# A change to a kernel

A Trainium2 kernel in raw Bass. Each change is traced through the code before it is run; then its result is given, and at the end why.

## The inputs

From the reference program:

~~~python
D_MODEL = 1024
BATCH = 1
SEQ = 2048
DEPTH = 1
DEC_BATCH = 8
DEC_SEQ = 4
PAST_LEN = 16384
PAGE_SIZE = 128
D_MIX = D_MODEL
CONV_CH = D_MIX // 2
CONV_WIDTH = 31
CONV_GROUPS = 4
MLSTM_HEADS = 4
MLSTM_WIDTH = D_MIX - CONV_CH
MLSTM_HEAD_DIM = MLSTM_WIDTH // MLSTM_HEADS
MLSTM_CHUNK = 64
D_FF = ((8 * D_MODEL // 3 + 127) // 128) * 128
FFN_CONV_WIDTH = 3
PLE_DIM = 256
EPS = 1e-6
OFF_Q = 2 * CONV_CH
OFF_K = OFF_Q + MLSTM_WIDTH
OFF_V = OFF_K + MLSTM_WIDTH
OFF_O = OFF_V + MLSTM_WIDTH
OFF_I = OFF_O + MLSTM_WIDTH
OFF_F = OFF_I + MLSTM_HEADS
IN_COLS = OFF_F + MLSTM_HEADS
kernel_name = "hymba_conformer_mlstm_convffn_step"
_drawn_inputs = setup_inputs
def setup_inputs(seed: int = 0) -> dict:
    key = jax.random.key(seed)
    ks = jax.random.split(key, 32)
    nrm = jax.random.normal
    f32 = jnp.float32
    def gain(kk, n):
        return 1.0 + 0.05 * nrm(kk, (DEPTH, n), f32)
    return {
        "x_prompt": nrm(ks[0], (BATCH, SEQ, D_MODEL), f32),
        "x_sample": nrm(ks[1], (DEC_BATCH, DEC_SEQ, D_MODEL), f32),
        "p_prompt": nrm(ks[2], (DEPTH, BATCH, SEQ, PLE_DIM), f32),
        "p_sample": nrm(ks[3], (DEPTH, DEC_BATCH, DEC_SEQ, PLE_DIM), f32),
        "state_conv_mix": 0.5 * nrm(ks[4], (DEPTH, DEC_BATCH, CONV_WIDTH - 1, CONV_CH), f32),
        "state_mlstm_C": 0.3 * nrm(ks[5], (DEPTH, DEC_BATCH, MLSTM_HEADS, MLSTM_HEAD_DIM, MLSTM_HEAD_DIM), f32),
        "state_mlstm_n": 0.5 * jnp.abs(nrm(ks[6], (DEPTH, DEC_BATCH, MLSTM_HEADS, MLSTM_HEAD_DIM), f32)),
        "state_mlstm_m": nrm(ks[7], (DEPTH, DEC_BATCH, MLSTM_HEADS), f32),
        "state_conv_ffn": nrm(ks[8], (DEPTH, DEC_BATCH, FFN_CONV_WIDTH - 1, 2 * D_FF), f32),
        "g_mix_pre": gain(ks[9], D_MODEL),
        "w_in": nrm(ks[10], (DEPTH, D_MODEL, IN_COLS), f32) * D_MODEL ** -0.5,
        "b_igate": 0.1 * nrm(ks[11], (DEPTH, MLSTM_HEADS), f32),
        "b_fgate": 3.0 + 0.5 * nrm(ks[12], (DEPTH, MLSTM_HEADS), f32),
        "w_conv_mix": nrm(ks[13], (DEPTH, CONV_WIDTH, CONV_CH), f32) * CONV_WIDTH ** -0.5,
        "b_conv_mix": 0.02 * nrm(ks[14], (DEPTH, CONV_CH), f32),
        "g_conv_norm": gain(ks[15], CONV_CH),
        "b_conv_norm": 0.02 * nrm(ks[16], (DEPTH, CONV_CH), f32),
        "g_mlstm_norm": gain(ks[17], MLSTM_WIDTH),
        "w_out": nrm(ks[18], (DEPTH, D_MIX, D_MODEL), f32) * D_MIX ** -0.5,
        "g_mix_post": gain(ks[19], D_MODEL),
        "g_ffn_pre": gain(ks[20], D_MODEL),
        "w_up": nrm(ks[21], (DEPTH, D_MODEL, 2 * D_FF), f32) * D_MODEL ** -0.5,
        "w_conv_ffn": nrm(ks[22], (DEPTH, FFN_CONV_WIDTH, 2 * D_FF), f32) * FFN_CONV_WIDTH ** -0.5,
        "b_conv_ffn": 0.02 * nrm(ks[23], (DEPTH, 2 * D_FF), f32),
        "w_down": nrm(ks[24], (DEPTH, D_FF, D_MODEL), f32) * D_FF ** -0.5,
        "g_ffn_post": gain(ks[25], D_MODEL),
        "g_ple": gain(ks[26], D_MODEL),
        "w_ple": nrm(ks[27], (DEPTH, PLE_DIM, D_MODEL), f32) * PLE_DIM ** -0.5,
        "w_ple_gate": nrm(ks[28], (DEPTH, D_MODEL, D_MODEL), f32) * D_MODEL ** -0.5,
    }
def setup_inputs(seed=0):
    import zlib
    import numpy as np
    out = dict(_drawn_inputs(seed))
    spreads = {}
    factors = {'b_conv_mix': 2.679, 'b_conv_norm': 4.698, 'b_conv_ffn': 3.649, 'g_ple': 23.189}
    for name, (base, spread) in spreads.items():
        noise = np.random.default_rng([zlib.crc32(name.encode()), seed]).standard_normal(out[name].shape)
        drawn = base * np.exp(spread * noise) if base else spread * noise
        out[name] = jnp.asarray(drawn.astype(out[name].dtype))
    for name, factor in factors.items():
        out[name] = (out[name] * factor).astype(out[name].dtype)
    return out
~~~

## The kernel

This version passes the check below. Parts that the changes do not touch are left out, as marked.

~~~python
from contextlib import ExitStack
import numpy as np
import concourse.bass as bass
from concourse import mybir
ALU = mybir.AluOpType
ACT = mybir.ActivationFunctionType
F32 = mybir.dt.float32
F32R = mybir.dt.float32r
BF16 = mybir.dt.bfloat16
P = 128
D = 1024
KD = D // P
SEQ, DEC_B, DEC_S = 2048, 8, 4
SAMP = DEC_B * DEC_S
TOK = SEQ + SAMP
NBLK = 5
T = TOK // NBLK
TP = T - SAMP
NCH = 4
# ... lines 20 to 23 left out
CT = 4
H = 4
# ... lines 26 to 30 left out
E1 = P + 1
GROUPS = 108
UNITS = 108
FRONT = 12
# ... lines 35 to 43 left out
        self.g_upa = G_EARLY + (0 if last else EARLY)
# ... lines 45 to 54 left out
AT = {last: Places(last) for last in (False, True)}
# ... lines 56 to 79 left out
def product_order(last):
    out = []
    for g in range(FRONT, AT[last].g_fin + len(FIN)):
# ... lines 83 to 86 left out
        elif g not in (AT[last].g_dna + 1, AT[last].g_dnb + 1):
# ... lines 88 to 99 left out
SPLIT_UNITS = [u for u in range(FRONT + UNITS)
# ... lines 101 to 109 left out
def source_of(u, last, mid=False):
    if u < FRONT:
        return W_EARLY + u
    if mid and G_OUT <= u < G_EARLY + TAIL:
        return W_EARLY + u - G_OUT if u < G_OUT + TAIL else u - FRONT - TAIL
    if u < G_EARLY:
        return u - FRONT
    if last:
        return u - FRONT if u < AT[True].u_fin else fin_row(u - AT[True].u_fin)
    if u < G_EARLY + EARLY:
        return W_EARLY + u - G_EARLY
    if u < AT[False].u_next:
        return u - FRONT - EARLY
# ... lines 123 to 130 left out
for _name, _n in (("g_mix_pre", 8), ("g_mix_post", 8), ("g_ffn_pre", 8), ("g_ffn_post", 8), ("g_ple", 8),
                  ("b_conv_mix", 4), ("g_conv_norm", 4), ("b_conv_norm", 4), ("g_mlstm_norm", 4),
                  ("b_conv_ffn", 2 * FT), ("w_conv_mix", CT * CW), ("w_conv_ffn", 3 * 2 * FT)):
# ... lines 134 to 136 left out
MIX = [("g", 12), ("g", 13), ("rows", 0), ("g", 14), ("A", 0), ("g", 15), ("B", 0), ("g", 16), ("C", 0),
       ("T1", 0), ("g", 17), ("A", 1), ("g", 18), ("root", 0), ("B", 1), ("g", 19), ("C", 1), ("T2", 0), ("g", 20),
       ("A", 2), ("g", 21), ("B", 2), ("g", 22), ("C", 2), ("g", 23), ("A", 3), ("half", 0), ("root", 1),
       ("B", 3), ("half", 1), ("C", 3), ("T2", 1), ("more", 0), ("T2", 2), ("more", 1)]
MIX_MID = MIX[:MIX.index(("half", 0))] + [
    ("root", 1), ("early", 0), ("B", 3), ("C", 3), ("root", 2), ("early", 1), ("T2", 1), ("half", 0), ("T2", 2),
    ("half", 1)]
MIX_FIRST = [("g", 12), ("g", 13), ("rows", 0), ("g", 14), ("A", 0), ("conv", 0), ("g", 15), ("B", 0), ("conv", 1),
             ("g", 16), ("C", 0), ("g", 17), ("A", 1), ("conv", 2), ("g", 18), ("B", 1),
             ("conv", 3), ("g", 19), ("C", 1), ("conv", 4),
# ... lines 147 to 154 stand in the diff
TAPS_BANK = [(c, k) for n in range(5) for c, k in ((0, 16 + n), (2, 2 * n), (1, 16 + n), (2, 2 * n + 1))] + [(0, 21), (2, 10)]
BANK_END = {0: 21, 1: 20, 2: 10}
TAPS_FIRST = [(c, k) for n in range(10)
              for c, k in ((0, 22 + n), (2, 11 + 2 * n), (3, (3 * n + 1) // 2), (1, 21 + n), (2, 12 + 2 * n), (3, (3 * n + 3) // 2))
              if k < CW and not (c == 3 and n % 2 and k == (3 * n + 3) // 2)]
# ... lines 160 to 166 left out
    def __init__(self, sem, per, ring=0, unit=1):
        self.sem, self.per, self.ring, self.unit = sem, per, ring, unit
    def done(self, blk, k):
        return blk * (self.per * self.unit) + (self.ring + k) * self.unit
    def free(self, blk, j):
        return blk * (self.per * self.unit) + (j + 1) * self.unit
def hymba_layer(nc, t):
    ctx = ExitStack()
    with ctx:
        def sb(name, shape, dt=F32):
            return ctx.enter_context(nc.sbuf_tensor(name, shape, dt))
# ... lines 178 to 192 left out
        a_ext = sb("a_ext", [P, CT, CW - 1 + T])
        a_dec = sb("a_dec", [P, CT, DEC_B, CW - 1 + DEC_S])
        cv = sb("cv", [P, CT, T])
# ... lines 196 to 198 left out
        c_carry = sb("c_carry", [P, H, E1])
# ... lines 200 to 210 left out
        v1 = out_room[:, 0:5 * E1].rearrange("p (c e) -> p c e", e=E1)
        k_tok = out_room[:, 5 * E1:5 * E1 + 5 * P].rearrange("p (c e) -> p c e", e=P)
        q_dec = out_room[:, 5 * (E1 + P):5 * (E1 + P) + DEC_B * (SAMP + DEC_S)]
        mixf = out_room[:, 4 * T:8 * T].rearrange("p (c t) -> p c t", c=4)
        conv_tok = f_room[:, 16 * T:16 * T + CT * 4 * P].rearrange("p (c n e) -> p c n e", c=CT, e=P)
        diag = f_room[:, 0:(CW - PRODUCTS_FROM) * P].rearrange("p (k e) -> p k e", e=P)
        w_raw_room = w_raw[:, :, :].rearrange("p r e -> p (r e)")
        wv_dec_a = w_raw_room[:, DEC_B * E1:(DEC_B + 6) * E1].rearrange("p (b e) -> p b e", e=E1)
        k_dec = w_raw_room[0:SAMP, (DEC_B + 6) * E1:(DEC_B + 6) * E1 + P]
        a_in_dec = w_raw_room[0:SAMP, (DEC_B + 6) * E1 + P:(DEC_B + 6) * E1 + P + SAMP]
        wv_dec_b = mix_room[:, 1680 + DEC_B * E1:1680 + (DEC_B + 2) * E1].rearrange("p (b e) -> p b e", e=E1)
        sq = temp_room[:, 0:4 * T].rearrange("p (r t) -> p r t", r=4)
        hf = temp_room[:, 4 * T:8 * T].rearrange("p (r t) -> p r t", r=4)
        h_tok = temp_room[:, 0:H * 5 * E1].rearrange("p (h c e) -> p h c e", h=H, e=E1)
        wexp = temp_room[:, H * 5 * E1:H * 5 * E1 + T]
        ext = temp_room[:, 0:4 * 434].rearrange("p (r s t) -> p r s t", r=2, s=2)
        wv = mix_room[:, 0:4 * E1].rearrange("p (c e) -> p c e", e=E1)
        c_st = mix_room[:, 516:516 + 4 * E1].rearrange("p (c e) -> p c e", e=E1)
        inter = mix_room[:, 1032:1032 + 5 * E1].rearrange("p (c e) -> p c e", e=E1)
        c_homes = (mix_room[:, 1680:1680 + DEC_B * E1], rows[:, 0:4, :].rearrange("p r t -> p (r t)")[:, 0:DEC_B * E1],
                   w_raw_room[:, 0:DEC_B * E1], f_room[:, 16 * T:16 * T + DEC_B * E1])
        c_dec = [home.rearrange("p (b e) -> p b e", e=E1) for home in c_homes]
# ... lines 233 to 255 left out
        winter = small[:, 32:52].rearrange("p (c h) -> p c h", h=H)
# ... lines 257 to 274 left out
        m0, m1, m2, m3, m4, m5 = (ctx.enter_context(nc.psum_tensor(f"m{i}", [P, 512], F32)) for i in range(6))
# ... lines 276 to 318 left out
        s_ln = signal("s_ln", 8)
# ... lines 320 to 338 left out
        s_inter = signal("s_inter", 4)
# ... lines 340 to 343 left out
        s_decq = signal("s_decq", 0)
        s_dec = signal("s_dec", 0)
        s_decint = signal("s_decint", 0)
# ... lines 347 to 367 left out
        def pieces_of(batch, last):
            size, tiles = LL if batch and last else LC, [i % 4 for i in BATCHES[batch]]
            return ([(i, n, size) for i in tiles for n in range(NCH)]
                    + ([(i, 4, SAMP) for i in tiles] if batch and last else []))
        def piece(batch, i, n, size):
            return h_tok[0:size, i, n, 0:P] if batch else conv_tok[0:size, i, n, :]
# ... lines 374 to 378 left out
        def _(sp):
# ... lines 380 to 402 left out
            def used(blk, last, u):
                back = UNITS if u < FRONT else 0
# ... lines 405 to 444 left out
            for u in range(FRONT, FRONT + RING):
                kept(UNITS + u)
                load_next(0, u)
            with sp.Fori(1, NBLK - 1) as blk:
                for u in range(FRONT + RING, FRONT + UNITS):
                    load_split(blk, False, u, mid=True)
                for u in range(FRONT, FRONT + RING):
                    load_next(blk, u)
            last_blk, at_last = NBLK - 1, AT[True]
            def final(dst, src):
# ... lines 455 to 461 stand in the diff
                elif u == at_last.g_upa + 6:
                    sp.wait_ge(s_cst.sem, s_cst.done(last_blk, H))
                    final(t["c_p"], c_carry[:, :, :])
                    sp.wait_ge(s_row.sem, s_row.done(last_blk, 1))
                    final(t["m_out"], m_row[:, 1:T + 1])
                elif u == at_last.u_fin:
# ... lines 468 to 489 left out
        def _(pe):
# ... lines 491 to 497 left out
            def group(blk, last, g, act, ready=None, part=None, then=None):
# ... lines 499 to 502 left out
                    for n in range(*(part or (0, len(blocks)))):
# ... lines 504 to 516 left out
                        elif not last and g in (2 * FRONT - 1, G_EARLY + EARLY - 1):
                            ins.then_inc(s_hread.sem, 1)
                        if then and n in then:
                            then[n]()
# ... lines 521 to 536 left out
            def next_total(blk):
                pe.wait_ge(s_mixf.sem, s_mixf.done(blk, CT))
# ... lines 539 to 545 left out
            def gates(then=None):
                    for k in range(KD):
# ... lines 548 to 551 left out
                        if then and k in then:
                            then[k]()
# ... lines 554 to 564 left out
            for i in range(FRONT):
# ... lines 566 to 570 left out
            def program(blk, last, mid=False):
# ... lines 572 to 575 left out
                def row_columns():
# ... lines 577 to 580 left out
                    if last:
                        ins = nc.tensor.transpose(m0[0:SAMP, 384:480], stack[0:96, TP:T], ident[0:96, 0:96])
                    ins.then_inc(s_rowT.sem, 1)
                def conv_to_tokens(c):
                    if first and c == 0:
                        pe.wait_ge(s_conv.sem, s_conv.done(blk, CT))
# ... lines 587 to 593 left out
                def conv_products(taps):
                    pe.wait_ge(s_gluuse.sem, s_gluuse.done(0, CT))
                    pe.wait_ge(s_diag.sem, taps[-1] + 1 - PRODUCTS_FROM)
                    for k in taps:
                        ins = mm(m5[:, 0:T], diag[:, k - PRODUCTS_FROM, :], a_ext[:, DIAGONAL, k:k + T],
                                 start=k == PRODUCTS_FROM, stop=k == CW - 1)
                    if taps[-1] == CW - 1:
                        ins.then_inc(s_convp.sem, 1)
# ... lines 602 to 607 stand in the diff
                        pe.wait_ge(s_mixf.sem, s_mixf.done(blk, CT + 1))
                    elif i and bank is m5:
                        pe.wait_ge(s_mixf.sem, s_mixf.done(blk, i))
                    for n in range(NCH):
                        if i < CT:
# ... lines 613 to 617 left out
                    if i >= CT and last:
                        ins = nc.tensor.transpose(bank[:, TP:T], h_tok[0:SAMP, i - 4, 4, 0:P], ident[0:SAMP, 0:SAMP])
                    ins.then_inc(s_t2.sem, 1)
                def head_a(i):
                    q, k, v = (qkv[:, i % 2, n, :] for n in range(3))
                    if i:
                        pe.wait_ge(s_cuse.sem, s_cuse.done(blk, i))
                        if last:
                            pe.wait_ge(s_cnew.sem, i)
                    else:
                        pe.wait_ge(s_col.sem, s_col.done(blk, 1))
                        pe.wait_ge(s_pieces.sem, s_pieces.done(blk, 1))
                    mm(m0[:, 0:T], sel_b[:, i, :], mask_b[:, int(last), :], start=True, stop=True)
                    pe.wait_ge(s_evac.sem, s_evac.done(blk, 12 + 3 * i + 3))
                    if first and i == 0:
                        pe.wait_ge(s_taps.sem, len(BANK_END))
                    for c in range(NCH):
                        at = slice(c * L, (c + 1) * L)
                        ins = mm(m1[0:L, at], k[:, at], q[:, at], start=True, stop=True)
                    if last:
                        ins = mm(m4[0:SAMP, 2 * P:2 * P + SAMP], k[:, TP:T], q[:, TP:T], start=True, stop=True)
                    ins.then_inc(s_a.sem, 1)
                    for dst, src in ((m2, k), (m3, v)):
                        for c in range(NCH):
                            ins = nc.tensor.transpose(dst[0:L, c * P:(c + 1) * P], src[:, c * L:(c + 1) * L], ident[:, :])
                    if last:
                        for n, src in enumerate((k, v)):
                            ins = nc.tensor.transpose(m4[0:SAMP, n * P:(n + 1) * P], src[:, TP:T], ident[:, :])
                    ins.then_inc(s_tkv.sem, 1)
                def head_b(i):
                    pe.wait_ge(s_ktok.sem, s_ktok.done(blk, i + 1))
                    pe.wait_ge(s_pm.sem, s_pm.done(blk, i + 1))
                    for c in range(3):
                        mm(m2[:, c * E1:(c + 1) * E1], k_tok[0:L, c, :], wv[0:L, c, :], start=True, stop=True)
# ... lines 652 to 655 left out
                    mm(m3[:, 0:E1], k_tok[0:L, 3, :], wv[0:L, 3, :], start=True, stop=True).then_inc(s_kv.sem, 1)
                def head_c(i):
                    q = qkv[:, i % 2, 0, :]
                    pe.wait_ge(s_cst.sem, s_cst.done(blk, i + 1))
                    if last:
                        pe.wait_ge(s_vdec.sem, i + 1)
                    for c in range(NCH):
                        at = slice(c * L, (c + 1) * L)
                        intra = m0[0:L, c * E1:(c + 1) * E1] if c < 3 else m1[0:L, 0:E1]
                        inter_ps = m4[0:L, c * E1:(c + 1) * E1] if c < 3 else m1[0:L, E1:2 * E1]
                        state = c_st[:, c, :]
                        mm(intra, wexp[0:L, at], v1[0:L, c, :], start=True, stop=True)
                        ins = mm(inter_ps, q[:, at], state, start=True, stop=True)
                    ins.then_inc(s_c.sem, 1)
                def head_decode(i):
# ... lines 671 to 673 left out
                    mm(m1[0:SAMP, 0:E1], wexp[0:SAMP, TP:T], v1[0:SAMP, 4, :], start=True, stop=True)
                    for b in range(DEC_B):
                        ins = mm(m1[0:SAMP, E1:2 * E1], q_dec[:, b * SAMP:(b + 1) * SAMP], c_dec[i][:, b, :],
                                 start=(b == 0), stop=(b == DEC_B - 1))
                    ins.then_inc(s_decq.sem, 1)
                def decode_state(i):
                    for dst, values in ((m0, wv_dec_a[0:SAMP, 0:3, :]), (m2, wv_dec_a[0:SAMP, 3:6, :]),
                                        (m3 if i < H - 1 else m1, wv_dec_b[0:SAMP, :, :])):
                        ins = mm(dst[:, 0:values.shape[1] * E1], k_dec, values, start=True, stop=True)
# ... lines 683 to 692 left out
                turns = TURNS_FIRST if first else TURNS_LAST if last else TURNS
                for what, i in MIX_MID if mid else MIX_FIRST if first else MIX_LAST:
                    if what == "conv":
                        conv_products(PRODUCTS_CONV[i])
                    elif what == "g":
                        turn = {turns["T1"]: conv_to_tokens, turns["T2"]: mix_to_features}.get(i)
                        then = {}
                        if turn:
                            for c in range(CT):
                                late = last or first and i == turns["T2"]
# ... lines 703 to 708 stand in the diff
                            then[0] = lambda: norm_spread(blk, n_next, bank=m5)
                        group(blk, last, i, h, then=then)
                    elif what == "early":
                        group(blk, last, early_at(i, mid), h, None if i else wait_h(m_next), None,
                              {1: lambda: head_c(H - 1)} if i else {5: lambda: head_b(H - 1)})
                    elif mid and what == "half":
                        group(blk, last, out_at(i, mid), f, None if i else wait_mix, (0, KD - 1),
                              {0: lambda: mix_to_features(KD - 1)} if i else None)
                    elif mid and (what in ("B", "C") and i == H - 1 or (what, i) == ("T2", 2)):
                        continue
                    elif what == "half":
                        group(blk, last, G_OUT + i, f, wait_mix if i == 0 else None, (0, CT))
                    elif what == "more":
                        group(blk, last, G_OUT + i, f, wait_mix if i == 0 else None, (CT, KD - 1))
                    elif what == "rows":
                        row_columns()
# ... lines 725 to 736 stand in the diff
                    elif what == "C":
                        head_c(i)
                def spread_of(n):
                    return lambda: norm_spread(blk, n)
# ... lines 741 to 744 left out
                for i in range(KD):
                    then = None
                    if first and i == 2:
                        then = {5: lambda: norm_total(blk, n_next, sums=m5)}
                    elif first and i == 3:
                        then = {2: lambda: norm_spread(blk, n_next, bank=m2)}
                    group(blk, last, out_at(i, mid), f, wait_mix if i == 0 else None, (KD - 1, KD) if i < 2 else None, then)
# ... lines 752 to 756 left out
                else:
                    then = {0: {3: total_of(n_mix), 5: spread_of(n_mix)}, 4: {4: total_of(n_ffn)}, 5: {1: spread_of(n_ffn)}}
                    if mid:
                        then = {0: {3: total_of(n_mix), 5: spread_of(n_mix)}, 4: {1: total_of(n_ffn), 6: spread_of(n_ffn)}}
                    for i in range(TAIL if mid else 0, EARLY):
                        group(blk, last, early_at(i, mid), h, wait_h(m_next) if i == 0 else None, None,
                              then.get(i - TAIL if mid else i))
                for half, (up, down) in enumerate(((at.g_upa, at.g_dna), (at.g_upb, at.g_dnb))):
                    if half == 0:
                        two_groups(blk, last, up, h, wait_h(m_ffn))
                        if last:
                            group(blk, last, up + 2, h, then={2: total_of(n_ffn), 5: spread_of(n_ffn)})
# ... lines 769 to 778 left out
                if not last:
                    then = {0: {4: total_of(n_post), 6: spread_of(n_post)}}
                    for i in range(LATE):
                        group(blk, last, at.g_next + i, h, wait_h(m_again) if i == 0 else None, None, then.get(i))
                    gates(None if first else {5: total_of(n_ple)})
                pe.wait_ge(s_plo.sem, s_plo.done(blk, 1))
                for n, (kind, i) in enumerate(FIN):
# ... lines 786 to 797 left out
                    elif i == 2 and last:
                        group(blk, last, at.g_fin + n, f, then={2: total_of(n_ple), 5: spread_of(n_ple)})
# ... lines 800 to 804 left out
        def _(act):
# ... lines 806 to 809 left out
            def high_part(u):
                r = SPLIT_NTH[u]
                for part, cols in enumerate(raw_parts):
# ... lines 813 to 815 left out
                    fn(w[:, u % RING, 0, cols], w_raw[:, r % RAW, cols], ACT.Copy).then_inc(s_hi.sem, 1)
# ... lines 817 to 830 left out
            def root(blk, n, sums=m4, total=None):
                act.wait_ge(s_total.sem, s_total.done(blk, total))
                fn(std[0:LC, :], sums[0:LC, 0:NCH], ACT.Sqrt, bias=eps[0:LC, :], scale=1.0 / D).then_inc(s_std.sem, 1)
            def high_h(blk, nth, m, i, dst, src):
                if nth is not None:
                    act.wait_ge(s_hf.sem, s_hf.done(blk, 8 * nth + i + 1))
                fn(dst[:, i, 0, :], src, ACT.Copy).then_inc(s_hhi.sem, 1)
            def front_group(blk, nth, i, split):
                g = i if not nth else early_at(i, 0 < blk) if i < EARLY else AT[False].g_next + i - EARLY
                src, c = projected(blk, g), i // 2
                if i < EARLY:
                    if i % 2 == 0:
                        act.wait_ge(s_gluuse.sem, s_gluuse.free(blk, 4 * nth + c))
                        fn(glu_v[:, c % 2, :], src, ACT.Copy).then_inc(s_evac.sem, 1)
# ... lines 845 to 849 left out
            def diagonals(taps):
                for k in taps:
                    at = VEC["w_conv_mix"] + DIAGONAL * CW + k
                    fn(diag[:, k - PRODUCTS_FROM, :], ident[:, :], ACT.Copy, scale=vecs[:, at:at + 1]).then_inc(s_diag.sem, 1)
            def gate_rows(blk, nth):
# ... lines 855 to 861 left out
                fn(row_t, row_t, ACT.Exp, scale=-1.0).then_inc(s_astep.sem, 1)
# ... lines 863 to 880 left out
            fn(wg[:, 0, :, :], w_gates[:, :, 0:GATES], ACT.Copy).then_inc(s_gate_hi.sem, 1)
# ... lines 882 to 885 left out
            for i in range(EARLY, FRONT):
                front_group(0, 0, i, True)
            act.wait_ge(s_states.sem, 16 * len(state_homes))
            def program(blk, last, split=False):
# ... lines 890 to 895 left out
                def mix_group(g):
                    i, n = divmod(g - 12, 3)
                    src = projected(blk, g)
                    fn(qkv[:, i % 2, n, :], src, ACT.Copy,
                       scale=float(P) ** -0.5 if n == 0 else 1.0).then_inc(s_evac.sem, 1)
                    split_next(blk, split, g)
                def columns():
                    act.wait_ge(s_rowT.sem, s_rowT.done(blk, 1))
                    for n, rows_n in ((NCH, L), (1, SAMP)) if last else ((NCH, L),):
                        c0 = 0 if n == NCH else NCH
                        src = m0[0:rows_n, c0 * 96:(c0 + n) * 96].rearrange("p (c r) -> p c r", r=96)
                        fn(wcol[0:rows_n, c0:c0 + n, :], src[:, :, 0:H], ACT.Copy)
                        fn(winter[0:rows_n, c0:c0 + n, :], src[:, :, 32:32 + H], ACT.Exp)
                        fn(enm[0:rows_n, c0:c0 + n, :], src[:, :, 64:64 + H], ACT.Exp)
                    if last:
                        fn(decay_row[:, 4:12], stack[32:32 + H, TP + DEC_S - 1:T:DEC_S], ACT.Exp)
                    fn(decay_row[:, 0:4], stack[32:32 + H, L - 1:NCH * L:L], ACT.Exp).then_inc(s_col.sem, 1)
                def conv_tokens():
                    for c in range(CT):
# ... lines 915 to 920 stand in the diff
                    fn(ln_std[0:LC, 0:n], ln_mv[0:LC, 0:n, 1], ACT.Sqrt, bias=eps[0:LC, :]).then_inc(s_lnstd.sem, 1)
                def shifted(batch, tiles):
                    act.wait_ge(s_lnshift.sem, (2 if last else 0) + batch + 1)
                    for k, (tile, n, size) in enumerate(pieces_of(batch, last)):
# ... lines 925 to 930 stand in the diff
                def load_state(i):
                    act.dma_start(c_dec[i], t["c_dec"][i]).then_inc(s_cin[i].sem, 16)
                def store_state(i):
                    act.wait_ge(s_cnew.sem, i + 1)
                    act.dma_start(t["c_s"][i], c_dec[i]).then_inc(s_cout[i].sem, 16)
                def conv_features():
                    for c in range(CT):
                        act.wait_ge(s_t2.sem, s_t2.done(blk, c + 1))
                        gain, bias = VEC["g_conv_norm"] + c, VEC["b_conv_norm"] + c
                        fn(mixf[:, c, :], m5[:, 0:T], ACT.Silu, bias=vecs[:, bias:bias + 1],
                           scale=vecs[:, gain:gain + 1]).then_inc(s_mixf.sem, 1)
                        high_mix(c)
                def high_mix(i):
                    act.wait_ge(s_mixf.sem, s_mixf.done(blk, i + 1))
                    fn(f[:, i, 0, :], mixf[:, i % 4, :], ACT.Copy).then_inc(s_mixhi.sem, 1)
                def head_a(i):
                    act.wait_ge(s_a.sem, s_a.done(blk, i + 1))
                    for c in range(NCH):
                        at = slice(c * L, (c + 1) * L)
                        ins = fn(wexp[0:L, at], m0[0:L, at], ACT.Exp, bias=wcol[0:L, c, i:i + 1])
                    ins.then_inc(s_wexp.sem, 1)
                    act.wait_ge(s_tkv.sem, s_tkv.done(blk, i + 1))
                    fn(k_tok[0:L, 0:NCH, :], m2[0:L, 0:NCH * P].rearrange("p (c e) -> p c e", e=P),
                       ACT.Copy).then_inc(s_ktok.sem, 1)
                    if last:
                        fn(wexp[0:SAMP, TP:T], m0[0:SAMP, TP:T], ACT.Exp, bias=wcol[0:SAMP, 4, i:i + 1])
                        fn(k_dec, m4[0:SAMP, 0:P], ACT.Copy)
                        fn(a_in_dec, m4[0:SAMP, 2 * P:2 * P + SAMP], ACT.Copy)
                        fn(v1[0:SAMP, 4, 0:P], m4[0:SAMP, P:2 * P], ACT.Copy).then_inc(s_vdec.sem, 1)
                        if i:
                            store_state(i - 1)
                def head_c(i):
                    act.wait_ge(s_c.sem, s_c.done(blk, i + 1))
                    for c in range(NCH):
                        src = m4[0:L, c * E1:(c + 1) * E1] if c < 3 else m1[0:L, E1:2 * E1]
                        ins = fn(inter[0:L, c, :], src, ACT.Copy, scale=winter[0:L, c, i:i + 1])
                    ins.then_inc(s_inter.sem, 1)
                    if i == H - 1 and split:
                        act.dma_start(x_next_b, t["x"][blk + 1, :, 4:8]).then_inc(s_xnb.sem, 16)
                    if last:
# ... lines 971 to 980 stand in the diff
                            act.wait_ge(s_xna.sem, s_xna.done(blk, 2))
                        elif k == 4:
                            act.wait_ge(s_xnb.sem, s_xnb.done(blk, 2))
                        act.wait_ge(s_squse.sem, s_squse.free(blk, 8 * n_next + k + 1))
                        fn(sq_next[k % 3], x_next(k, True), ACT.Square).then_inc(s_sq.sem, 1)
                def next_high(tiles):
                    for k in tiles:
                        if k < KD - 1:
                            act.wait_ge(s_hread.sem, s_hread.done(blk, k + 1))
                        else:
                            act.wait_ge(s_proj.sem, s_proj.done(blk, 2 * FRONT))
                        high_h(blk, hf_next, m_next, k, h, x_next(k, True))
                for what, i in MIX_MID if mid else MIX_FIRST if split else MIX_LAST:
                    if what == "g":
# ... lines 995 to 1004 left out
                    elif what == "rows":
# ... lines 1006 to 1014 left out
                    elif what == "T1":
                        conv_tokens()
                    elif what == "T2" and i == 0:
# ... lines 1018 to 1020 left out
                    elif what == "T2":
                        for k in BATCHES[i]:
                            high_mix(k)
                            if not mid and k == CT:
# ... lines 1025 to 1032 left out
                    elif what == "root":
# ... lines 1034 to 1036 left out
                        elif not mid and i == 1:
                            shifted(1, (4,))
                    elif what == "early" and i == 0:
                        act.wait_ge(s_kv.sem, s_kv.done(blk, H))
                        front_group(blk, 1, 0, False)
                    elif what == "A":
                        head_a(i)
# ... lines 1044 to 1047 left out
                    elif what == "C":
                        head_c(i)
# ... lines 1050 to 1053 left out
                for i in range(KD):
# ... lines 1055 to 1058 left out
                    fn(out[:, i, :], src, ACT.Copy).then_inc(s_evac.sem, 1)
# ... lines 1060 to 1085 left out
                def last_high(i, gain, dst, first):
                    act.wait_ge(s_xres.sem, s_xres.done(blk, first + i + 1))
                    at_gain = VEC[gain] + i
                    fn(dst[:, i, 0, :], x[:, i, :], ACT.Copy, scale=vecs[:, at_gain:at_gain + 1]).then_inc(s_hhi.sem, 1)
# ... lines 1090 to 1097 left out
                def last_factor(n):
                    act.wait_ge(s_rb.sem, s_rb.done(blk, n + 1))
                    fn(r_last, m3[:, 0:T], ACT.Copy).then_inc(s_rlast.sem, 1)
# ... lines 1101 to 1132 left out
                def up_pair(j, g):
# ... lines 1134 to 1144 left out
                    for n in range(2):
                        src = projected(blk, g + n)
                        fn(s[:, n, 2:2 + T], src, ACT.Copy).then_inc(s_evac.sem, 1)
# ... lines 1148 to 1154 left out
                def high_f(j):
                    act.wait_ge(s_ff.sem, s_ff.done(blk, j + 1))
                    fn(f[:, j % FH, 0, :], facc[j % 3][1][:, 0:T], ACT.Copy).then_inc(s_fhi.sem, 1)
                for half, (up, down) in enumerate(((at.g_upa, at.g_dna), (at.g_upb, at.g_dnb))):
# ... lines 1159 to 1171 left out
                    if last and half:
                        act.wait_ge(s_p.sem, s_p.done(blk, 1))
                        act.wait_ge(s_proj.sem, s_proj.done(blk, down))
                        fn(p_last[:, :, 0, :], p_raw, ACT.Copy).then_inc(s_phi.sem, 1)
                    for i in range(KD):
# ... lines 1177 to 1179 left out
                        if half == 0:
                            fn(out[:, i, :], src, ACT.Copy).then_inc(s_evac.sem, 1)
# ... lines 1182 to 1185 left out
                        fn(hf[:, i % 4, :], src, ACT.Copy).then_inc(s_evac.sem, 1)
# ... lines 1187 to 1205 left out
                def finish(n):
                    kind, i = FIN[n]
                    src = projected(blk, at.g_fin + n)
                    if kind == "ple" and last:
                        fn(ple_last(i), src, ACT.Copy).then_inc(s_evac.sem, 1)
                    elif kind == "ple":
                        act.wait_ge(s_xres.sem, s_xres.done(blk, KD + i + 1))
                        fn(ple_t[:, i, :], src, ACT.Copy).then_inc(s_evac.sem, 1)
# ... lines 1214 to 1235 left out
                else:
# ... lines 1237 to 1239 left out
                    fn(f[:, KD:KD + PLE, 0, :], p_raw, ACT.Copy).then_inc(s_phi.sem, 1)
# ... lines 1241 to 1273 left out
        def _(dve):
# ... lines 1275 to 1293 left out
            def program(blk, last, next_last=False, first=False, opening=False):
# ... lines 1295 to 1371 left out
                def add_residual_last(n, gain, n_after, m, low_gain, dst):
                    dve.wait_ge(s_rb.sem, s_rb.done(blk, n + 1))
                    marks = []
                    def scale(i):
# ... lines 1376 to 1533 left out
                def batch_stats(batch, done=0, end=None):
                    pieces = pieces_of(batch, last)
                    for k, (i, n, size) in enumerate(pieces):
                        if not done <= k < (end or len(pieces)):
                            continue
                        if batch == 0 and n == 0:
                            dve.wait_ge(s_ctok.sem, s_ctok.done(blk, i + 1))
                        ins = v.bn_stats(ln_bn[0:size, k, :], piece(batch, i, n, size))
# ... lines 1542 to 1548 left out
                def batch_factor(batch):
                    n = len(pieces_of(batch, last))
                    dve.wait_ge(s_lnstd.sem, s_lnstd.done(blk, batch + 1))
                    link(v.reciprocal(ln_rs[0:LC, 0:n], ln_std[0:LC, 0:n]))
                    if not mid and batch < 2:
                        v.scalar_tensor_tensor(ln_shift[0:LC, 0:n], ln_mv[0:LC, 0:n, 0], -1.0, ln_rs[0:LC, 0:n], ALU.mult,
                                               ALU.mult).then_inc(s_lnshift.sem, 1)
                def batch_apply(batch, tiles=None):
                    pieces = pieces_of(batch, last)
                    if tiles is None:
                        batch_factor(batch)
                    for i in tiles or BATCHES[batch]:
                        for k, (tile, n, size) in enumerate(pieces):
                            if tile != i % 4:
                                continue
                            src = piece(batch, tile, n, size)
                            ins = v.tensor_scalar(src, src, ln_mv[0:size, k, 0:1], ln_rs[0:size, k:k + 1],
                                                  ALU.subtract, ALU.mult)
                        ins.then_inc(s_ln.sem, 1)
                def batch_behind(batch, tiles):
                    for i in tiles:
                        for k, (tile, n, size) in enumerate(pieces_of(batch, last)):
# ... lines 1571 to 1577 stand in the diff
                        ins.then_inc(s_ln.sem, 1)
                def low_mix(i):
                    dve.wait_ge(s_mixhi.sem, s_mixhi.done(blk, i + 1))
                    v.tensor_tensor(f[:, i, 1, :], mixf[:, i % 4, :], f[:, i, 0, :].bitcast(F32),
                                    ALU.subtract).then_inc(s_mix.sem, 1)
                def head_a(i):
                    if i == 0:
                        dve.wait_ge(s_col.sem, s_col.done(blk, 1))
                        v.tensor_tensor(decay_x, decay_row.unsqueeze(1).to_broadcast((H, H, NCH + DEC_B)),
                                        ident[0:H, 0:H].unsqueeze(2).to_broadcast((H, H, NCH + DEC_B)),
                                        ALU.mult).then_inc(s_decx.sem, 1)
                    dve.wait_ge(s_tkv.sem, s_tkv.done(blk, i + 1))
                    if i == 0:
                        v.memset(v1[:, :, P:E1], 1.0)
                        if last:
                            v.memset(q_dec, 0.0)
                    n = mark(v.tensor_copy(v1[0:L, 0:NCH, 0:P], m3[0:L, 0:NCH * P].rearrange("p (c e) -> p c e", e=P)))
                    dve.wait_ge(s_wexp.sem, s_wexp.done(blk, i + 1))
                    after(n)
                    n = mark(v.tensor_tensor(wv[0:L, :, :], v1[0:L, 0:NCH, :],
                                             wexp[0:L, L - 1:NCH * L:L].unsqueeze(2).to_broadcast((L, NCH, E1)),
                                             ALU.mult))
                    after(n)
                    v.tensor_tensor(wexp[0:L, 0:NCH * L], wexp[0:L, 0:NCH * L], m1[0:L, 0:NCH * L],
                                    ALU.mult).then_inc(s_pm.sem, 1)
                def decode_inputs(i):
                    dve.wait_ge(s_vdec.sem, i + 1)
                    for dst, b0, nb in ((wv_dec_a, 0, 6), (wv_dec_b, 6, 2)):
                        n = mark(v.tensor_tensor(dst[0:SAMP, :, :],
                                                 v1[0:SAMP, 4, :].unsqueeze(1).to_broadcast((SAMP, nb, E1)),
                                                 wexp[0:SAMP, TP + b0 * DEC_S + DEC_S - 1:TP + (b0 + nb) * DEC_S:DEC_S]
                                                 .unsqueeze(2).to_broadcast((SAMP, nb, E1)), ALU.mult))
                    v.tensor_copy(q_dec.rearrange("p (b r) -> p b r", r=SAMP + DEC_S)[:, :, 0:DEC_S],
                                  qkv[:, i % 2, 0, TP:T].rearrange("p (b r) -> p b r", r=DEC_S))
                    after(n)
                    v.tensor_tensor(wexp[0:SAMP, TP:T], wexp[0:SAMP, TP:T], a_in_dec, ALU.mult).then_inc(s_qdec.sem, 1)
                def head_b(i):
# ... lines 1615 to 1619 left out
                    for c in range(NCH):
                        kv = m2[:, c * E1:(c + 1) * E1] if c < 3 else m3[:, 0:E1]
# ... lines 1622 to 1626 left out
                def divide(i, c0, n, size):
                    part = h_tok[0:size, i, c0:c0 + n, :]
                    d = den[0:size, c0:c0 + n]
                    sums = part[:, :, P:E1]
# ... lines 1631 to 1635 left out
                def head_c(i, between=()):
                    dve.wait_ge(s_inter.sem, s_inter.done(blk, i + 1))
                    v.tensor_tensor(h_tok[0:L, i, 0:3, :], m0[0:L, 0:3 * E1].rearrange("p (c e) -> p c e", e=E1),
                                    inter[0:L, 0:3, :], ALU.add)
                    v.tensor_tensor(h_tok[0:L, i, 3, :], m1[0:L, 0:E1], inter[0:L, 3, :], ALU.add).then_inc(s_cuse.sem, 1)
                    dve.wait_ge(s_cuse.sem, s_cuse.done(blk, i + 1))
                    divide(i, 0, NCH, L)
                    for k in between:
                        mixed(k)
                    if last:
                        if i < H - 1:
                            decayed = state_decay(i)
                        dve.wait_ge(s_decint.sem, i + 1)
                        n = mark(v.tensor_tensor(h_tok[0:SAMP, i, 4, :], m1[0:SAMP, 0:E1], inter[0:SAMP, 4, :], ALU.add))
                        if i < H - 1:
                            after(decayed)
                            state_add(i)
                        after(n)
                        divide(i, 4, 1, SAMP)
                def state_decay(i):
                    dve.wait_ge(s_decq.sem, i + 1)
                    return mark(v.tensor_tensor(c_dec[i], c_dec[i],
                                                decay[:, i, 4:12].unsqueeze(2).to_broadcast((P, DEC_B, E1)), ALU.mult))
                def state_add(i):
                    dve.wait_ge(s_dec.sem, i + 1)
                    for src, b0, nb in ((m0, 0, 3), (m2, 3, 3), (m3 if i < H - 1 else m1, 6, 2)):
                        ins = v.tensor_tensor(c_dec[i][:, b0:b0 + nb, :], c_dec[i][:, b0:b0 + nb, :],
                                              src[:, 0:nb * E1].rearrange("p (b e) -> p b e", e=E1), ALU.add)
                    ins.then_inc(s_cnew.sem, 1)
                last_of = {c: 0 for c in range(CT)}
# ... lines 1666 to 1668 left out
                def mixed(i):
                    dve.wait_ge(s_t2.sem, s_t2.done(blk, 4 + i + 1))
                    bank = ((m5, m4, m2, m3) if last else (m5, m2, m3, m5))[i]
                    v.scalar_tensor_tensor(mixf[:, i, :], bank[:, 0:T], col("g_mlstm_norm", i), sig_o[:, i, :], ALU.mult,
                                           ALU.mult).then_inc(s_mixf.sem, 1)
                if last:
                    head_a(0)
                    head_b(0)
                    decode_inputs(0)
                    head_c(0)
                    head_a(1)
                    batch_stats(0)
                    head_b(1)
                    batch_factor(0)
                    decode_inputs(1)
# ... lines 1684 to 1694 stand in the diff
                    head_a(3)
                    batch_stats(1, 3 * NCH)
# ... lines 1697 to 1705 stand in the diff
                    low_mix(5)
                    low_mix(6)
                    mixed(3)
                    low_mix(7)
                elif opening:
                    head_a(0)
# ... lines 1712 to 1714 left out
                    head_c(0)
                    taps(3)
                    head_a(1)
# ... lines 1718 to 1720 left out
                    head_c(1)
                    taps(6)
                    head_a(2)
# ... lines 1724 to 1726 left out
                    batch_apply(0, range(CT))
                    head_c(2)
                    for c in range(2):
                        low_mix(c)
                    batch_stats(1, 0, 2 * NCH)
                    for c in range(2, CT):
                        low_mix(c)
                    head_a(3)
# ... lines 1735 to 1737 left out
                    batch_behind(1, (5, 6))
                    head_c(3, [0])
                    batch_stats(2)
                    low_mix(4)
                    mixed(1)
                    mixed(2)
                    low_mix(5)
                    batch_apply(2)
                    low_mix(6)
                    mixed(3)
                    low_mix(7)
                else:
                    head_a(0)
                    head_b(0)
                    sum_squares(n_next, range(3))
                    head_c(0)
                    head_a(1)
# ... lines 1755 to 1759 left out
                    head_c(1)
                    for c in range(CT):
                        low_mix(c)
                    head_a(2)
# ... lines 1764 to 1768 left out
                    head_c(2)
                    low_next(m_next, range(KD))
                    head_a(H - 1)
# ... lines 1772 to 1774 left out
                    head_c(H - 1)
                    batch_stats(2)
                    for i in range(3):
                        mixed(i)
                    low_mix(4)
                    low_mix(5)
                    batch_apply(2)
                    low_mix(6)
                    mixed(3)
                    low_mix(7)
# ... lines 1785 to 2073 left out
~~~

## The check

Each version is built for the chip and then run in the instruction-level simulator with its race detector on. The run must end, and the outputs must be finite and agree with the reference within bounds. A version can fail by a data race, a semaphore race, a deadlock, NaN or inf, wrong values, a read of memory that it has not written, or a refusal by the build. The simulator fills memory that was never written with NaN and refuses most reads of bytes that still belong to an earlier tile.

## Change 1, to the kernel above

~~~diff
--- before.py
+++ after.py
@@ -147,8 +147,8 @@
              ("g", 20), ("A", 2), ("T1", 0), ("g", 21), ("B", 2), ("g", 22), ("root", 0), ("C", 2), ("T2", 0),
              ("g", 23)] + MIX[MIX.index(("A", 3)):]
 MIX_LAST = [step for step in MIX if step != ("T2", 0)]
-MIX_LAST.insert(MIX_LAST.index(("A", 2)) + 1, ("T2", 0))
-TURNS_FIRST, TURNS, TURNS_LAST = {"T1": 21, "T2": 23}, {"T1": 17, "T2": 20}, {"T1": 17, "T2": 21}
+MIX_LAST.insert(MIX_LAST.index(("B", 2)) + 1, ("T2", 0))
+TURNS_FIRST, TURNS, TURNS_LAST = {"T1": 21, "T2": 23}, {"T1": 17, "T2": 20}, {"T1": 17, "T2": 22}
 DIAGONAL = CT - 1
 PRODUCTS_FROM = 15
 PRODUCTS_CONV = (range(15, 18), range(18, 22), range(22, 25), range(25, 28), range(28, CW))
@@ -455,7 +455,7 @@
                 sp.dma_start(dst, src).then_inc(s_end.sem, 16)
             for u in range(FRONT + RING, UNITS):
                 load_split(last_blk, True, u)
-                if u == 2 * FRONT - 4:
+                if u == at_last.g_upa + 8:
                     sp.wait_ge(s_gluuse.sem, s_gluuse.done(last_blk - 1, 8))
                     final(t["conv_mix_p"], a_ext[:, :, TP:TP + CW - 1])
                     final(t["conv_mix_s"], a_dec[:, :, :, DEC_S:])
@@ -602,6 +602,8 @@
                 def mix_to_features(i):
                     pe.wait_ge(s_ln.sem, s_ln.done(blk, i + 1))
                     bank = ({5: m4, 6: m2, 7: m3} if last else {5: m2, 6: m3}).get(i, m5)
+                    if last and i == CT + 1:
+                        pe.wait_ge(s_inter.sem, s_inter.done(blk, H))
                     if mid and i == CT:
                         pe.wait_ge(s_hf.sem, s_hf.done(blk, 8 * hf_next + 8))
                     elif mid and i == KD - 1:
@@ -703,6 +705,8 @@
                                 then[min(2 * c + 2, KD - 1) if late else 2 * c] = lambda c=c: turn(c)
                         if last and i in (17, 20, 23):
                             then[3] = lambda: decode((i - 17) // 3)
+                        if last and i in (15, 18, 21):
+                            then[1] = lambda: head_a((i - 15) // 3)
                         if mid and i == 21:
                             then[0] = lambda: next_total(blk)
                         elif mid and i == 22:
@@ -725,12 +729,12 @@
                     elif what == "T2" and i > 0:
                         for k in BATCHES[i]:
                             mix_to_features(k)
-                            if last and k == CT:
+                            if last and k == CT + 1:
                                 head_decode(H - 1)
                             elif k == BATCHES[1][-1] and not mid:
                                 pe.wait_ge(s_cuse.sem, s_cuse.done(blk, H))
                                 warm(m0, 12 if last else 16)
-                    elif what == "A":
+                    elif what == "A" and (not last or i == H - 1):
                         head_a(i)
                     elif what == "B":
                         head_b(i)
@@ -915,6 +919,8 @@
                         act.wait_ge(s_t1.sem, s_t1.done(blk, c + 1))
                         fn(conv_tok[0:LC, c, :, :], m5[0:LC, 0:NCH * P].rearrange("p (n e) -> p n e", e=P),
                            ACT.Copy).then_inc(s_ctok.sem, 1)
+                        if last and c == 0:
+                            decoded(0)
                 def batch_root(batch):
                     n = len(BATCHES[batch]) * (NCH + (1 if batch and last else 0))
                     act.wait_ge(s_lnvar.sem, s_lnvar.done(blk, batch + 1))
@@ -925,6 +931,8 @@
                         if tile + 4 * batch not in tiles:
                             continue
                         src = piece(batch, tile, n, size)
+                        if last and tile + 4 * batch == 6 and n == 4:
+                            act.wait_ge(s_ln.sem, s_ln.done(blk, 6))
                         ins = fn(src, src, ACT.Identity, bias=ln_shift[0:size, k:k + 1], scale=ln_rs[0:size, k:k + 1])
                         if n == (4 if batch and last else NCH - 1):
                             ins.then_inc(s_ln.sem, 1)
@@ -971,10 +979,13 @@
                         if i == 1:
                             shifted(0, (0, 1))
                         elif i == H - 1:
-                            shifted(1, (5, 6))
-                        act.wait_ge(s_decq.sem, i + 1)
-                        fn(inter[0:SAMP, 4, :], m1[0:SAMP, E1:2 * E1], ACT.Copy,
-                           scale=winter[0:SAMP, 4, i:i + 1]).then_inc(s_decint.sem, 1)
+                            shifted(1, (6,))
+                        if i:
+                            decoded(i)
+                def decoded(i):
+                    act.wait_ge(s_decq.sem, i + 1)
+                    fn(inter[0:SAMP, 4, :], m1[0:SAMP, E1:2 * E1], ACT.Copy,
+                       scale=winter[0:SAMP, 4, i:i + 1]).then_inc(s_decint.sem, 1)
                 def next_squares(tiles):
                     for k in tiles:
                         if k == 0:
@@ -1571,7 +1582,7 @@
                             if tile != i % 4:
                                 continue
                             src = piece(batch, tile, n, size)
-                            if n == NCH - 1:
+                            if n == (4 if last else NCH - 1):
                                 dve.wait_ge(s_ln.sem, s_ln.done(blk, i))
                             ins = v.tensor_scalar(src, src, ln_mv[0:size, k, 0:1], ln_rs[0:size, k:k + 1],
                                                   ALU.subtract, ALU.mult)
@@ -1684,11 +1695,10 @@
                     head_c(1)
                     batch_apply(0, (2, 3))
                     head_a(2)
-                    for c in range(CT - 1):
-                        low_mix(c)
                     head_b(2)
                     decode_inputs(2)
-                    low_mix(CT - 1)
+                    for c in range(CT):
+                        low_mix(c)
                     batch_stats(1, 0, 2 * NCH)
                     head_c(2)
                     batch_stats(1, 2 * NCH, 3 * NCH)
@@ -1697,9 +1707,9 @@
                     head_b(3)
                     batch_factor(1)
                     decode_inputs(3)
-                    head_c(3, [0])
+                    batch_behind(1, (5,))
+                    head_c(3, [0, 1])
                     batch_stats(2)
-                    mixed(1)
                     mixed(2)
                     low_mix(4)
                     batch_apply(2)
~~~

### Trace

1. The hunks, in order.
- `MIX_LAST` puts `("T2", 0)` after `("B", 2)` instead of `("A", 2)`. `TURNS_LAST["T2"]` goes from 21 to 22 (PE transposes into m5, ACT `conv_features`).
- SP: the `conv_mix_p`/`conv_mix_s` stores move from u = 20 to u = `g_upa + 8` (`a_ext`, `a_dec`, `s_end`).
- PE `mix_to_features(5)` in the last block gains a wait on `s_inter` (bank m4).
- PE: `head_a(0..2)` of the last block run as `then[1]` inside groups 15, 18, 21 (m0 to m4).
- PE: `head_decode(3)` follows tile 5 instead of tile 4 (m1). "A" steps are skipped except i = 3.
- ACT: `decoded(0)` moves from `head_c(0)` into `conv_tokens`, after c = 0 (m1, `inter`, `s_decint`).
- ACT `shifted`: tile 6, n = 4 waits for `s_ln` 6.
- ACT `head_c(3)` shifts tile 6 only, and `decoded` becomes a function.
- DVE `batch_behind`: its wait moves to n = 4 in the last block.
- DVE: the four `low_mix` move after `decode_inputs(2)`.
- DVE: `batch_behind(1, (5,))` is added, and `mixed(1)` goes into `head_c(3, [0, 1])`.

2. Lists. The last block now has g20, A2, g21, B2, T2.0, g22, C2, g23, A3, half0, root1, B3, half1, C3, T2.1, and so on. `MIX_FIRST` and `MIX_MID` are built from `MIX`, so only the last block changes. In g22 the turns fall at `min(2 * c + 2, KD - 1)` = 2, 4, 6, 7. In g17 they fall at the same keys, with `decode(0)` at 3. Key 1 of groups 15, 18 and 21 is otherwise empty. The lambda reads `i` late, but `group` calls it in the same trip, so the value is right.

3. `head_a` inside a group: can PE wait on something that needs that group to end? For i = 0 in g15, `s_evac.done(blk, 15)` needs the evacuation of g14. ACT does g14, then A0, then g15. For i = 1 in g18 the count 18 needs g17, evacuated before ACT's A1. For i = 2 in g21 the count 21 needs g20, likewise. ACT's `head_a` waits for `s_a` and `s_tkv`, which PE issues before g18's remaining blocks. The g18 evacuation comes after A1 in ACT's list, so there is no cycle.

4. The other waits in `head_a(1)`: `s_cuse.done(blk, 1)` and `s_cnew >= 1`. DVE `head_c(0)` gives the first, and `state_add(0)` the second. `state_add(0)` follows the wait for `s_decint >= 1`, and needs the decode of g17, before g18 on PE. `s_cnew` also stands behind the DVE reads of m0, m2, m3 and m1, so the new writes of those banks are ordered. m4 is covered because `s_cuse` follows DVE's wait for `s_inter`.

5. `decoded(0)` in `conv_tokens`: does ACT now wait in a circle? PE g17 runs `conv_to_tokens(0)` at 2, `decode(0)` at 3 and `conv_to_tokens(1)` at 4. ACT copies tile 0, waits `s_decq >= 1`, copies m1, then takes tile 1. The orders match trip by trip. PE already put `conv_to_tokens(0)` before the decode, so `s_decq` gains no new condition. The waits in lines 587 to 593 and 671 to 673 are left out, but their place in PE order is unchanged here. `decoded` is defined later in `program` than `conv_tokens`, yet before any call. Closed by `if i:` in `head_c`: each head gets exactly one `s_decint` increment.

6. `inter[0:SAMP, 4, :]` as rewritten by `decoded(1)`: it needs `s_decq` 2, from `decode(1)` in g20, after PE passed `s_cnew >= 1` in `head_a(1)`. DVE read the old row before `state_add(0)`. Ordered.

7. The T2.0 move. PE g22 transposes need `s_ln` 1 to 4: ACT `shifted(0, (0, 1))` in its `head_c(1)` and DVE `batch_apply(0, (2, 3))` before `head_a(2)`. ACT runs `conv_features` before the g22 evacuation, while PE issues the turns inside g22. DVE: `head_b(2)` needs PE's B2, which precedes g22; `decode_inputs(2)` needs `s_vdec` 3 from ACT's A2; then `low_mix(0..3)` need `s_mixhi`. PE `head_c(2)` needs `s_cst` 3, already given. `wait_mix` for half0 comes later still. No cycle.

8. Does an alias break with the later transposes? `c_dec[3]` is `f_room[16T : 16T + 1032]`, the first part of `conv_tok`. The place of `load_state(3)` is in left-out lines. `c_dec[3]` must be loaded after `conv_features` has seen the first three `s_t2`. The shown lines do not say whether the load hangs on the T2 step, so this stays a small residue. `mixf` starts at 4T = 1664, and `q_dec` ends at 1290 + 283 or thereabouts; exactly, 5 * 257 + 8 * 36 = 1573. No overlap with the later `low_mix` reads.

9. Batch 1, counted. `BATCHES[1]` is tiles 4, 5, 6 (12 pieces, then three sample pieces at k = 12 to 14). ACT `shifted(1, (4,))` ends at n = 4 and brings `s_ln` to 5. DVE `batch_behind(1, (5,))` does n = 0..3, waits `s_ln` 5 at n = 4, and its last instruction gives 6. ACT tile 6 waits 6 at n = 4, and gives 7. DVE `batch_apply(2)` follows `mixed(2)`, which needs `s_t2` 7, behind PE's wait for `s_ln` 7; it gives 8. Every value has one source, so no semaphore race. With the old condition the DVE wait would sit at n = 3; at n = 4 it still precedes the incrementing instruction.

10. Does that chain close? ACT's shift at root1 needs `s_lnshift` from `batch_factor(1)`, after DVE `head_b(3)`, which needs PE's B3. PE reaches B3 through A3 and half0, neither needing root1's shift. DVE `batch_behind` then waits on ACT work already issued. ACT `head_c(3)` waits for `s_ln` 6, given before DVE enters `head_c(3)`. Closed.

11. `mixed(1)` inside `head_c(3)`: it waits `s_t2` 6, from `mix_to_features(5)`. PE needs `s_ln` 6 (step 9) and `s_inter.done(blk, H)`, incremented by ACT before its shift. Neither needs `s_decq` 4. PE then issues `head_decode(3)`, ACT finishes tile 6 and meets `s_decq` 4, and DVE meets `s_decint` 4. Had tile 5 stayed after the decode, DVE could still proceed. With the printed order no cycle arises.

12. Bank m4 for tile 5: ACT reads m4 in `head_c(3)` for `inter`. The Trainium skill's PSUM page says two engines on one bank and quadrant at once collide, so this access needs a semaphore. The `s_inter` wait is it: the increment is on the last of the four ACT copies, and ACT is a strict FIFO. The next reader, `mixed(1)`, takes m4 by `(m5, m4, m2, m3)[1]`. At k = 6 the `elif` still runs `warm(m0, 12)` after `s_cuse` 4.

13. `batch_stats(2)` against ACT still reading batch 1 factors: tile 6 reads `ln_rs` and `ln_shift` at k = 8 to 11 and 14. `batch_factor(2)` writes `ln_rs` 0 to 4 and no `ln_shift`, and comes after `mixed(2)`. No overlap.

14. SP stores: u = 40 if `g_upa` is `G_EARLY` = 32; u = 38 is already a case in the same chain, and 20 was inside the range, so 40 is reached. The `s_gluuse` wait is kept. The question is whether anything overwrites `a_ext` or `a_dec` late in the last block; no printed line does, and both are their own tensors. Views in left-out lines could alias them; nothing printed shows it.

15. Weighing: no fault follows from the printed lines. The riskiest new access is PE's m4 write for tile 5 ahead of `head_decode(3)`, closed by `pe.wait_ge(s_inter.sem, s_inter.done(blk, H))`. The residue is the unseen place of `load_state(3)` and late views of `a_ext`. The forecast is a pass.

Verdict before the run: it passes the check (chance of passing: 81 in 100).

### Result

The version passed the check. It also gave the right result on a Trainium2 chip.

## Why change 1 passed

A near version failed with a data race:

~~~text
PsumBankConflict: PSUM bank conflict (core 0): PE WRITE(m4) and the earlier Activation READ(m4) both use PSUM bank 6, partitions 0-31, and nothing orders them: the earlier instruction is Activation instruction #1672 and engine PE is only synchronized with Activation instructions through #1669.
Prior Instruction I-21278 : ACT Activation out=[dt.float32@mix_room_set+1290:[[2970, 96], [1, 129]]] in=[dt.float32@m4_set+258:[[512, 96], [1, 129]], 0, dt.float32@small_set+43:[[416, 96], [1, 1]], 0] func=ActivationFunctionType.Copy 
[cut]
~~~

From that version to this one:

~~~diff
--- before.py
+++ after.py
@@ -603,4 +603,6 @@
                     pe.wait_ge(s_ln.sem, s_ln.done(blk, i + 1))
                     bank = ({5: m4, 6: m2, 7: m3} if last else {5: m2, 6: m3}).get(i, m5)
+                    if last and i == CT + 1:
+                        pe.wait_ge(s_inter.sem, s_inter.done(blk, H))
                     if mid and i == CT:
                         pe.wait_ge(s_hf.sem, s_hf.done(blk, 8 * hf_next + 8))
~~~

The easiest break was PE's write of m4 for tile 5. `mix_to_features(5)` puts its transposes in m4, which ACT's `head_c(3)` reads for `inter`.

In the kernel before the change, ACT shifted tile 5 itself: `shifted(1, (5, 6))` stands after the `inter` copies. So PE's wait for `s_ln` 6 also ordered it behind those reads. Now DVE's `batch_behind(1, (5,))` gives `s_ln` 6, having waited only for `s_ln` 5, which ACT raises at `root` 1, before `head_c(3)`. Tile 5 also moved ahead of `head_decode(3)`.

The new line `pe.wait_ge(s_inter.sem, s_inter.done(blk, H))` restores the order: the increment rides on the last of the four copies.

The near version lacks exactly that line. Its message names ACT reading m4 at +258 (2 × 129, so c = 2) into `mix_room` +1290 (1032 + 258), scaled from `small` +43 (32 + 2·4 + 3, so head 3). PE was synchronized with ACT only through #1669, and the read is #1672. The PE instruction is cut from the message; likely it is the tile-5 transpose. The deciding rule, that two engines on one PSUM bank and quadrant need ordering, is on the skill's PSUM page and in the message.

The trace in hindsight. The forecast was right. Step 12 decided it: it named the m4 hazard and the `s_inter` wait that closes it. It did not say why the wait became needed, namely that `s_ln` 6 passed from ACT to DVE and that tile 5 moved ahead of `head_decode(3)`; steps 9 and 1 hold those facts.

One false figure, in step 8: "1290 + 283". `q_dec` starts at 1285 and is 288 long; the total 1573, given in the same sentence, is right. Step 1 also says that the four `low_mix` move; only the first three do, since `low_mix(CT - 1)` already stood after `decode_inputs(2)`.

Step 11's "DVE could still proceed" rests on the left-out waits of `head_decode` and was not run. Steps 8 and 14 left open the place of `load_state(3)` and late views of `a_ext`; the pass shows no fault there in this run. Step 14's 32 for `G_EARLY` also rests on a left-out line.

To carry over. When a tile's work moves from one engine to another, check which PSUM reads its old semaphore increment also ordered, and see that the later writer of that bank still waits for those reads.
